# A change to a kernel

A Trainium2 kernel in raw Bass. Each change is traced through the code before it is run; then its result is given, and at the end why.

## The inputs

From the reference program:

~~~python
D_MODEL = 1024
BATCH = 1
SEQ = 512
DEPTH = 1
DEC_BATCH = 8
DEC_SEQ = 8
PAST_LEN = 4096
PAGE_SIZE = 128
N_HEADS = 8
HEAD_K = D_MODEL // N_HEADS
HEAD_V = D_MODEL // N_HEADS
QK_WIDTH = N_HEADS * HEAD_K
V_WIDTH = N_HEADS * HEAD_V
QKV_WIDTH = 2 * QK_WIDTH + V_WIDTH
SHORT_CONV = 4
CHUNK = 64
CONF_WIDTH = D_MODEL
CONF_KERNEL = 31
D_FF = 4 * D_MODEL
EPS = 1e-6
IN_WIDTH = QKV_WIDTH + 2 * N_HEADS + V_WIDTH + 2 * CONF_WIDTH + 2 * D_MODEL
kernel_name = 'hybrid_gdn_conformer_step'
_drawn_inputs = setup_inputs
def setup_inputs(seed: int = 0) -> dict:
    key = jax.random.key(seed)
    ks = jax.random.split(key, 24)
    nrm = jax.random.normal
    x_prompt = nrm(ks[0], (BATCH, SEQ, D_MODEL), jnp.float32)
    x_sample = nrm(ks[1], (DEC_BATCH, DEC_SEQ, D_MODEL), jnp.float32)
    state_delta = nrm(ks[2], (DEPTH, DEC_BATCH, N_HEADS, HEAD_K, HEAD_V), jnp.float32) * HEAD_K ** -0.5
    state_qkv_conv = nrm(ks[3], (DEPTH, DEC_BATCH, SHORT_CONV - 1, QKV_WIDTH), jnp.float32)
    state_conf_conv = nrm(ks[4], (DEPTH, DEC_BATCH, CONF_KERNEL - 1, CONF_WIDTH), jnp.float32)
    w_in = nrm(ks[5], (DEPTH, D_MODEL, IN_WIDTH), jnp.float32) * D_MODEL ** -0.5
    conv_qkv_w = nrm(ks[6], (DEPTH, SHORT_CONV, QKV_WIDTH), jnp.float32) * SHORT_CONV ** -0.5
    a_log = jnp.log(jax.random.uniform(ks[7], (DEPTH, N_HEADS), jnp.float32, 1.0, 16.0))
    dt = jnp.exp(jax.random.uniform(ks[8], (DEPTH, N_HEADS), jnp.float32, np.log(1e-3), np.log(1e-1)))
    dt_bias = dt + jnp.log(-jnp.expm1(-dt))
    delta_norm_g = 1.0 + 0.1 * nrm(ks[9], (DEPTH, HEAD_V), jnp.float32)
    conf_dw_w = nrm(ks[10], (DEPTH, CONF_KERNEL, CONF_WIDTH), jnp.float32) * CONF_KERNEL ** -0.5
    conf_dw_b = 0.02 * nrm(ks[11], (DEPTH, CONF_WIDTH), jnp.float32)
    conf_ln_g = 1.0 + 0.1 * nrm(ks[12], (DEPTH, CONF_WIDTH), jnp.float32)
    conf_ln_b = 0.02 * nrm(ks[13], (DEPTH, CONF_WIDTH), jnp.float32)
    w_out = nrm(ks[14], (DEPTH, D_MODEL, D_MODEL), jnp.float32) * D_MODEL ** -0.5
    g_pre_mix = 1.0 + 0.1 * nrm(ks[15], (DEPTH, D_MODEL), jnp.float32)
    g_post_mix = 1.0 + 0.1 * nrm(ks[16], (DEPTH, D_MODEL), jnp.float32)
    g_pre_ffn = 1.0 + 0.1 * nrm(ks[17], (DEPTH, D_MODEL), jnp.float32)
    g_post_ffn = 1.0 + 0.1 * nrm(ks[18], (DEPTH, D_MODEL), jnp.float32)
    w_up = nrm(ks[19], (DEPTH, D_MODEL, D_FF), jnp.float32) * D_MODEL ** -0.5
    w_down = nrm(ks[20], (DEPTH, D_FF, D_MODEL), jnp.float32) * D_FF ** -0.5
    return {'x_prompt': x_prompt, 'x_sample': x_sample,
            'state_delta': state_delta, 'state_qkv_conv': state_qkv_conv,
            'state_conf_conv': state_conf_conv,
            'w_in': w_in, 'conv_qkv_w': conv_qkv_w, 'a_log': a_log, 'dt_bias': dt_bias,
            'delta_norm_g': delta_norm_g, 'conf_dw_w': conf_dw_w, 'conf_dw_b': conf_dw_b,
            'conf_ln_g': conf_ln_g, 'conf_ln_b': conf_ln_b, 'w_out': w_out,
            'g_pre_mix': g_pre_mix, 'g_post_mix': g_post_mix, 'g_pre_ffn': g_pre_ffn,
            'g_post_ffn': g_post_ffn, 'w_up': w_up, 'w_down': w_down}
def setup_inputs(seed=0):
    import zlib
    import numpy as np
    out = dict(_drawn_inputs(seed))
    spreads = {}
    factors = {'conf_ln_b': 5.136}
    for name, (base, spread) in spreads.items():
        noise = np.random.default_rng([zlib.crc32(name.encode()), seed]).standard_normal(out[name].shape)
        drawn = base * np.exp(spread * noise) if base else spread * noise
        out[name] = jnp.asarray(drawn.astype(out[name].dtype))
    for name, factor in factors.items():
        out[name] = (out[name] * factor).astype(out[name].dtype)
    return out
~~~

## The kernel

This version passes the check below. Parts that the changes do not touch are left out, as marked.

~~~python
from contextlib import ExitStack
import numpy as np
import concourse.bass as bass
import concourse.mybir as mybir
F32 = mybir.dt.float32
F32R = mybir.dt.float32r
BF16 = mybir.dt.bfloat16
ACT = mybir.ActivationFunctionType
ALU = mybir.AluOpType
P = 128
D = 1024
H = 8
KB = D // P
# ... lines 14 to 16 left out
TOK = SEQ + SMP
HALF = TOK // 2
TILES = SEQ // P
QK_TAPS, CF_TAPS = 4, 31
EXT = SEQ + QK_TAPS - 1
EXS = LS + QK_TAPS - 1
GXT = SEQ + CF_TAPS - 1
GXS = LS + CF_TAPS - 1
EPS = 1e-6
BIG = 1e30
FFN_GROUPS = 4
# ... lines 28 to 34 stand in the diff
LEVELS_S = 3
Z, GA, GB, CA, CB, Q, K, V = range(8)
FIRST = {0: CA, 1: CB, 2: Q, 3: K, 4: V}
MIDDLE = {0: Q, 1: K, 2: V, 3: CA, 4: CB, 5: Z, 6: GA}
LAST = {0: Z, 1: GA, 2: GB, 3: GB, 4: GB, 5: GB, 6: GB, 7: GB, 8: GB, 9: GB}
# ... lines 40 to 46 left out
W_BUF = ((0, 1, 0, 1, 2), (0, 1, 0, 1, 0, 1, 2), (0, 1) * 5)
RAW_BACK, RAW_BACK_LAST = (3, 3, 3, 7, 4, 4, 4), (3, 3, 3, 7, 4, 4, 4, 4, 4, 4)
W_BACK, W_BACK_LAST = (3, 3, 2, 2, 2, 2, 7), (3, 3) + (2,) * 8
OUT_RAW = (18, 18, 18, 10)
OUT_BANKS = (2, 3, 0, 1)
# ... lines 52 to 59 stand in the diff
OFF, _o = {}, 0
for _n, _w in _LAYOUT:
    OFF[_n] = (_o, _o + _w)
    _o += _w
CONSTS = _o
WIDE = OFF["big"][0]
PARAMS = ["pre_mix", "post_mix", "pre_ffn", "post_ffn", "ln_g", "ln_b", "delta_g"]
TAPW = 3 * QK_TAPS + CF_TAPS + 1
HALO = 3 * NS * (QK_TAPS - 1) + NS * (CF_TAPS - 1)
def build(nc, x_t, w_all, w_log, log_par, consts, params, taps, halos, s_in,
          y_out, s_prompt, s_sample, qkv_rows, conf_rows):
    with ExitStack() as ctx:
        def sb(name, width, dt=F32):
            return ctx.enter_context(nc.sbuf_tensor(name, [P, width], dt))
        def sem(name):
            return ctx.enter_context(nc.semaphore(name))
        names = [("kn", TOK), ("qn", TOK), ("eg", TOK), ("dm", TOK), ("db", TOK), ("at", TOK),
# ... lines 77 to 82 left out
                 ("us", SMP), ("cs0", SMP), ("cs1", SMP), ("sig", TOK), ("zs", TOK)]
        work_at = -(-nc.sbuf_base // 32) * 32
# ... lines 85 to 91 left out
        xt = nc.alloc_sbuf_tensor_at("xt", [P, KB, TOK], F32, offset=work_at)
        f_hi = nc.alloc_sbuf_tensor_at("f_hi", [P, KB, TOK], F32R, offset=work_at + 4 * KB * TOK)
        f_lo = nc.alloc_sbuf_tensor_at("f_lo", [P, KB, TOK], F32R, offset=work_at + 8 * KB * TOK)
        f_tmp = nc.alloc_sbuf_tensor_at("f_tmp", [P, 4, TOK], F32, offset=work_at + 12 * KB * TOK)
        w_more = [nc.alloc_sbuf_tensor_at(f"w_more{i}", [P, 2, KB, P], F32R, offset=work_at + 4 * at_)
# ... lines 97 to 103 stand in the diff
        conf_at = -(-nc.sbuf_base // 32) * 32
        conf = blocks("conf")
        p_hi = nc.alloc_sbuf_tensor_at("p_hi", [P, KB, TOK], F32R, offset=conf_at)
        p_lo = nc.alloc_sbuf_tensor_at("p_lo", [P, KB, TOK], F32R, offset=gate_at)
        raw = ctx.enter_context(nc.sbuf_tensor("raw", [P, RING, KB, P], F32))
        w_hi = ctx.enter_context(nc.sbuf_tensor("w_hi", [P, 3, KB, P], F32R))
        w_lo = ctx.enter_context(nc.sbuf_tensor("w_lo", [P, 3, KB, P], F32R))
# ... lines 111 to 120 left out
        csum = sb("csum", TOK)
        ps = ctx.enter_context(nc.psum_tensor("ps", [P, 8, 512], F32))
        mask_at = sum(w for _, w in names[:[nm for nm, _ in names].index("u")])
        mask_in = work[:, mask_at:mask_at + CONSTS - WIDE]
        inv, log_rows = v["zs"], v["vt"][0:2 * H, 0:TOK]
        def con(nm, rows=P):
            a, b = OFF[nm]
            return cst[0:rows, a:b] if b <= WIDE else masks[0:rows, a - WIDE:b - WIDE]
# ... lines 129 to 134 left out
        def pcol(nm, k):
            a = PARAMS.index(nm) * KB + k
            return par[:, a:a + 1]
# ... lines 138 to 141 left out
        def g2(i):
            return ps[:, 4 + i:6 + i, 0:HALF]
        def two(ap):
            return ap.rearrange("p (a b) -> p a b", a=2)
# ... lines 146 to 157 left out
        def half_ps(h):
            return ps[:, h, 0:HALF]
# ... lines 160 to 178 left out
        G, GAM, EGAM, KOF, BETA = range(5)
# ... lines 180 to 186 left out
        y_stored = sem("y_stored")
        w_high, w_low, job_done = sem("w_high"), sem("w_low"), sem("job_done")
        act_read = sem("act_read")
        dve_read = sem("dve_read")
# ... lines 191 to 194 left out
        squares, sums, scale = sem("squares"), sem("sums"), sem("scale")
# ... lines 196 to 220 left out
        var_ps, xc_pair = sem("var_ps"), sem("xc_pair")
        ln_scale, ln_scaled, b_silu, b_gated = sem("ln_scale"), sem("ln_scaled"), sem("b_silu"), sem("b_gated")
        mixed = sem("mixed")
        y_sq, y_sum, ms_ps, ms_scale = sem("y_sq"), sem("y_sum"), sem("ms_ps"), sem("ms_scale")
# ... lines 225 to 231 stand in the diff
        def first(n):
            return isinstance(n, int) and n == 0
        def n_is(n, i):
            return isinstance(n, int) and n == i
# ... lines 236 to 254 left out
        def landed_out(m, off):
            return 16 * (2 * (m - 8) + OUT_RAW[(off + 2) % RING] + off // RING + 1)
        def w_buf(n, j):
            return W_BUF[0 if first(n) else 2 if last(n) else 1][j]
# ... lines 259 to 264 stand in the diff
            b = {0: 2, 3: 0, 4: 1}[off] if n_is(m, 8) else \
                (2, None, 0, 1)[off] if n_is(m, 9) and off < 4 else off % 2
            return w_hi[:, b], w_lo[:, b]
        def half_of(ap, h):
            return ap[:, h * HALF:(h + 1) * HALF]
        def out_ps(i):
            return half_ps(OUT_BANKS[i % 4])
        def lead_ps(j, h):
# ... lines 273 to 278 stand in the diff
            nm = ("c4", "extq", "extk", "extv", "qc", "kc", "vc", "gext")[k]
            return v[nm][:, 0:TOK]
        mid_sum, out_sum = sem("mid_sum"), sem("out_sum")
        o_log, f_square, tmi_ready = sem("o_log"), sem("f_square"), sem("tmi_ready")
        masks_landed, pair_sums = sem("masks_landed"), sem("pair_sums")
        y_ready_p, out_scaled_p = sem("y_ready_p"), sem("out_scaled_p")
        out_gained = sem("out_gained")
# ... lines 286 to 288 left out
        def _(sp):
            def proj_weights(n, j):
                at = base(n) + j
                if first(n):
                    if j == 4:
                        sp.wait_ge(w_high, 1)
                        sp.wait_ge(w_low, 1)
                else:
                    back = RAW_BACK_LAST[j] if last(n) else RAW_BACK[j]
                    sp.wait_ge(w_high, at - back + 1)
                    sp.wait_ge(w_low, at - back + 1)
# ... lines 300 to 302 left out
            def weights(m, off):
                j = 8 * m + off
                r = (off + 2) % RING
                sp.wait_ge(w_high, j - RING + 1)
                sp.wait_ge(w_low, j - RING + 1)
# ... lines 308 to 369 left out
            with sp.Fori(2, H) as n:
# ... lines 371 to 374 left out
            sp.wait_ge(head_out, H + 1)
            for h in range(2):
                sp.dma_start(xt[:, :, h * HALF:(h + 1) * HALF],
                             x_t[:, :, h * HALF:(h + 1) * HALF]).then_inc(x_again[h], 16)
# ... lines 379 to 391 stand in the diff
        @block.tensor
        def _(pe):
            mm = nc.tensor.matmul
            def segment(m, off, i, hi, lo, waits=None, free=()):
                if i == 0:
                    pe.wait_ge(w_high, 8 * m + off + 1)
                    pe.wait_ge(w_low, 8 * m + off + 1)
# ... lines 399 to 401 left out
                u, l_ = weight(m, off)
                for k in (2 * i, 2 * i + 1):
                    if waits:
                        pe.wait_ge(waits[0], waits[1] + k + 1)
                    for p3, (a, b) in enumerate(((u, hi), (l_, hi), (u, lo))):
                        for h in range(2):
                            r = mm(ps[:, 2 * w + h, 0:HALF], a[:, k],
                                   b[:, k, h * HALF:(h + 1) * HALF],
                                   start=k == 0 and p3 == 0, stop=k == KB - 1 and p3 == 2)
                if i == 3:
                    r.then_inc(job_done, 2)
            def dense(n, s):
                done = sum(spread(n)[:s])
                for i in range(done, done + spread(n)[s]):
                    j, r = divmod(i, PASS_MM)
                    if first(n):
                        j += 2
                    h, r = divmod(r, PASS_MM // 2)
                    k, p3 = divmod(r, 3)
                    at, w = base(n) + j, w_buf(n, j)
                    if r == 0:
                        if h == 0:
                            pe.wait_ge(w_high, at + 1)
                            pe.wait_ge(w_low, at + 1)
                        if last(n) and j == 8:
                            pe.wait_ge(ln_scaled, KB)
                        elif last(n) and j == 9:
                            pe.wait_ge(act_read, 2 * at - 3 + h)
                        else:
                            pe.wait_ge(act_read, 2 + h if first(n) and j == 2 else 2 * at - 1 + h)
# ... lines 432 to 436 left out
                    if r == PASS_MM // 2 - 1:
                        t.then_inc(job_done, 1)
            def half_mm(dst, m, off, h, k):
                u, l_ = weight(m, off)
# ... lines 441 to 444 left out
            def ones_half(dst, src):
                return mm(dst, con("ones"), src, start=True, stop=True)
            def ones_sum(dst, src, start=True, stop=True):
                for h in range(2):
                    r = mm(dst[:, h], con("ones"), src[:, h * HALF:(h + 1) * HALF],
                           start=start, stop=stop)
                return r
            def raw_job(j):
                pe.wait_ge(w_high, j + 1)
# ... lines 454 to 487 left out
            def phase(n):
                gdn, proj = not first(n), not last(n)
                segs = 0
                for s in range(32):
# ... lines 492 to 626 left out
                    if s == (30 if last(n) else 31):
                        pe.wait_ge(o_sq, n)
                        pe.wait_ge(o_read, 2 * n)
                        ones_sum(g2(2), v["gk"]).then_inc(o_sums, 1)
                    if last(n) and s == 13:
                        pe.wait_ge(csum_done, H + 1)
                        ones_sum(job_ps(1), csum).then_inc(mu_ps, 1)
# ... lines 634 to 644 left out
            def out_job(i, ks):
                h, j = divmod(i, H)
                if ks[0] == 0:
                    if h == 0:
                        pe.wait_ge(w_high, OUT_JOB0 + j + 1)
                        pe.wait_ge(w_low, OUT_JOB0 + j + 1)
                    pe.wait_ge(act_read, 125 + i)
# ... lines 652 to 655 left out
                if ks[-1] == KB - 1:
                    r.then_inc(job_done, 1)
# ... lines 658 to 661 left out
            for i in range(2, 2 * H):
                out_job(i, range(KB))
                if i == H:
                    pe.wait_ge(y_sum, H)
                    ones_half(half_ps(4), half_of(csum, 0)).then_inc(ms_ps, 1)
            def lead():
                for j in range(LEAD):
                    pe.wait_ge(w_high, FFN_JOB0 + j + 1)
                    pe.wait_ge(w_low, FFN_JOB0 + j + 1)
                    pe.wait_ge(act_read, 141 + j)
                    for k in range(KB):
# ... lines 673 to 675 left out
                        if j == 0 and k == 3:
                            pe.wait_ge(y_sum, 2 * H)
                            ones_half(half_ps(5), half_of(csum, 1)).then_inc(ms_ps, 1)
                    r.then_inc(job_done, 1)
                pe.wait_ge(act_read, 144)
                for k in range(KB):
                    pe.wait_ge(in_ready, 32 + k + 1)
                    for j in range(LEAD):
                        r = half_mm(lead_ps(j, 1), 9, j, 1, k)
                        if k == KB - 1:
                            r.then_inc(job_done, 1)
            def group(gr, tail=False):
                m = 2 * gr + 9
                if first(gr):
                    lead()
                for j in range(LEAD if first(gr) else 0, 8):
# ... lines 692 to 710 stand in the diff
            out = []
            for j in range(10 if last(n) else PER):
                if half_slot(n, j, 1) + 1 != s:
                    continue
                if last(n):
                    out += [(n, j + 2)] if j < 8 else []
                elif j < 4:
                    out.append((n, j + 2))
                elif j < 6:
# ... lines 720 to 738 left out
        def _(act):
            A = nc.scalar.activation
            def log_exp():
                act.preload_act_table_set("natural_log_exp_and_others")
            def proj_split(n, j):
                act.wait_ge(raw_landed[raw_slot(n, j)], landed(n, j))
                if first(n):
                    if j in (2, 3):
                        act.wait_ge(job_done, 2 * (j - 1))
                else:
                    act.wait_ge(job_done, 2 * (base(n) + j - w_back(n, j) + 1))
                nc.scalar.copy(w_hi[:, w_buf(n, j)], raw[:, raw_slot(n, j)]).then_inc(w_high, 1)
            OUT_FREE = {1: (var_ps, 1), 2: (ln_scale, 2), 3: (job_done, 126), 4: (job_done, 128), 5: (o_sums, H),
                        7: (states_stored, 32 * H)}
            LEAD_FREE = {0: (job_done, 137), 1: (head_out, H + 2), 2: (job_done, 140), 3: (job_done, 141)}
            def split(m, off):
                act.wait_ge(raw_landed[(off + 2) % RING], landed_out(m, off))
# ... lines 756 to 761 stand in the diff
                    act.wait_ge(job_done, 16 * m + 2 * off - 2)
                nc.scalar.copy(weight(m, off)[0], raw[:, (off + 2) % RING]).then_inc(w_high, 1)
            act.sem_inc(o_log, 1)
            act.wait_ge(par_landed, 16)
            for k in range(KB):
                if k % 2 == 0:
                    act.wait_ge(x_landed[k // 2], 16)
                A(p_hi[:, k], xt[:, k], ACT.Copy, scale=pcol("pre_mix", k)).then_inc(raw_high, 1)
# ... lines 770 to 772 left out
            for k in range(4):
                A(o_a[:, 2 * k:2 * k + 2], xt[:, 2 * k:2 * k + 2], ACT.Square).then_inc(squares, 1)
            proj_split(0, 2)
            log_exp()
            act.wait_ge(consts_landed, 16)
            act.wait_ge(sums, 1)
            A(two(inv), g2(0), ACT.Ln, scale=1.0 / D, bias=con("eps")).then_inc(scale, 1)
            act.wait_ge(scale, 1)
            A(inv, inv, ACT.Exp, scale=-0.5).then_inc(scale, 1)
            for k in range(KB):
                act.wait_ge(x_scaled, k + 1)
                A(in_hi[:, k], o_a[:, k], ACT.Copy, scale=pcol("pre_mix", k)).then_inc(high_ready, 1)
                if k == 4:
                    act.wait_ge(pair_read, 1)
                    act.sem_inc(act_read, 2)
                    act.wait_ge(pair_read, 2)
                    A(v["sig"], v["sig"], ACT.Sigmoid).then_inc(act_read, 2)
            def logits():
                sc = v["um"][:, 200:440]
                lp = g(3)[:, 0:80].rearrange("p (t c) -> p t c", t=5)
                log_exp()
                act.wait_ge(log_landed, 32)
                A(sc[:, 160:168], lpar[:, H:2 * H], ACT.Exp)
# ... lines 796 to 800 left out
                A(sc[:, 80:120], sc[:, 40:80], ACT.Exp, scale=-1.0).then_inc(log_act, 1)
                act.wait_ge(log_act, 3)
                A(sc[:, 120:160], sc[:, 80:120], ACT.Ln, bias=1.0).then_inc(log_act, 1)
            def decay_exps():
                act.wait_ge(log_dve, 5)
                A(cols[:, 80:120], g(2)[:, 0:40], ACT.Exp).then_inc(cols_ready, 1)
                A(cols[:, 120:160], g(2)[:, 64:104], ACT.Exp).then_inc(cols_ready, 1)
# ... lines 808 to 811 left out
            def square_k(n):
                act.wait_ge(act_conv, 3 * n + 2)
                A(v["vt"][:, 0:TOK], v["kc"], ACT.Square).then_inc(kq_sq, 1)
            def square_q():
                A(v["gk"][:, 0:TOK], v["qc"], ACT.Square).then_inc(kq_sq, 1)
            def half_read(n, pos, j, h):
                src, at = dense_ps(n, pos, h), slice(h * HALF, (h + 1) * HALF)
                if j == Z:
                    A(v["zs"][:, at], src, ACT.Silu).then_inc(act_read, 1)
                if j == GA or j == CB:
                    A(v["sig"][:, at], src, ACT.Sigmoid).then_inc(act_read, 1)
# ... lines 823 to 835 left out
            def phase(n):
                gdn = not first(n)
                for s in range(33):
# ... lines 839 to 863 left out
                    if gdn and s == (11 if last(n) else 19):
# ... lines 865 to 868 left out
                        A(dst[:, SEQ:TOK], v["c31"][:, SEQ:TOK], ACT.Identity,
                          bias=ct[:, CF_TAPS:CF_TAPS + 1]).then_inc(conf_ready, 1)
# ... lines 871 to 921 left out
                    if s in (22, 24, 26, 28):
                        c = (s - 22) // 2
                        act.wait_ge(u_ps, TILES * n - 3 + c)
                        A(tile(v["u"], c), g(1)[:, 0:P], ACT.Copy,
                          scale=hc[:, 5 * BETA + c:5 * BETA + c + 1]).then_inc(u_ready, 1)
                    if last(n) and s in (24, 26):
                        for k in range(2 * s - 48, 2 * s - 44):
                            act.wait_ge(ln_scaled, k + 1)
                            A(conf[:, k], conf[:, k], ACT.Silu, scale=pcol("ln_g", k),
                              bias=pcol("ln_b", k)).then_inc(b_silu, 1)
                    if s == 25:
                        act.wait_ge(us_ps, n)
                        A(smw(v["u"]), g(2)[0:SMP, 0:P], ACT.Copy,
                          scale=hc[0:SMP, 5 * BETA + 4:5 * BETA + 5]).then_inc(us_ready, 1)
# ... lines 936 to 964 left out
            def o_factor(h):
                A(half_of(v["vc"], h), g2(2)[:, h], ACT.Ln, scale=1.0 / P, bias=con("eps")).then_inc(o_log, 1)
                act.wait_ge(o_log, H + 1 + h)
                A(g2(2)[:, h], half_of(v["vc"], h), ACT.Exp, scale=-0.5).then_inc(o_scale, 1)
            def mid_factor(h):
                act.wait_ge(ms_ps, h + 1)
                A(half_of(o_a[:, 7], h), half_ps(4 + h), ACT.Ln, scale=1.0 / D,
                  bias=con("eps")).then_inc(ms_scale, 1)
                act.wait_ge(ms_scale, 2 * h + 1)
                A(half_ps(4 + h), half_of(o_a[:, 7], h), ACT.Exp, scale=-0.5).then_inc(ms_scale, 1)
            def mid_high(k, h):
                act.wait_ge(mid_ready, 8 * h + k + 1)
                A(half_of(in_hi[:, k], h), half_of(conf[:, k], h), ACT.Copy,
                  scale=pcol("pre_ffn", k)).then_inc(high_ready, 1)
            def out_read(i):
                h, j = divmod(i, H)
                act.wait_ge(job_done, 129 + i)
                if i >= 4:
                    act.wait_ge(y_sum, i - 3)
                A(y_square(i), out_ps(i), ACT.Square).then_inc(y_sq, 1)
                A(half_of(gate[:, j], h), out_ps(i), ACT.Copy, scale=pcol("post_mix", j)).then_inc(act_read, 1)
            act.wait_ge(job_done, 127)
# ... lines 987 to 993 left out
            split(8, 3)
            o_factor(1)
            act.wait_ge(job_done, 128)
            half_read(H, 9, GB, 1)
            split(8, 4)
            log_exp()
            for i in range(H):
                for k in range(2 * i, min(2 * i + 2, KB)):
                    mixed_high(k, 1)
                if i < 3:
                    split(8, 5 + i)
# ... lines 1005 to 1007 left out
            for i in range(H + 1, 2 * H):
                if i in (H + 1, H + 2, H + 4, H + 5):
                    split(9, {H + 1: 0, H + 2: 1, H + 4: 2, H + 5: 3}[i])
# ... lines 1011 to 1014 left out
            def lead_relu(j, h):
                act.wait_ge(job_done, 145 + 3 * h + j)
                A(half_of(relu_at(0, j), h), lead_ps(j, h), ACT.Relu).then_inc(act_read, 1)
            for k in range(KB):
                mid_high(k, 1)
                if k in (0, 3, 5):
                    lead_relu((0, 3, 5).index(k), 0)
            for j in range(LEAD):
                lead_relu(j, 1)
                act.wait_ge(act_read, 148 + j)
                A(f_hi[:, j], relu_at(0, j), ACT.Square).then_inc(f_high, 1)
            def group(gr, tail=False):
                m = 2 * gr + 9
# ... lines 1028 to 1034 stand in the diff
                    act.wait_ge(act_read, 16 * gr + 2 * (73 + j))
                    A(f_hi[:, j], f_tmp[:, j % 2], ACT.Square).then_inc(f_high, 1)
# ... lines 1037 to 1071 stand in the diff
            def tt(out, a, b, op):
                return ve.tensor_tensor(out, a, b, op)
            def stt(out, a, s_, b, op0, op1):
                return ve.scalar_tensor_tensor(out=out, in0=a, scalar=s_, in1=b, op0=op0, op1=op1)
            for e in EXTS:
                ve.memset(e[:, 0:QK_TAPS - 1], 0.0)
            ve.memset(v["gext"][:, 0:CF_TAPS - 1], 0.0)
            ve.memset(csum[:], 0.0).then_inc(csum_done, 1)
# ... lines 1080 to 1083 left out
            def split_first(j):
                dve.wait_ge(w_high, j + 1)
                tt(w_lo[:, j], raw[:, raw_slot(0, j)], w_hi[:, j].bitcast(F32), ALU.subtract).then_inc(w_low_first, 1)
            dve.wait_ge(par_landed, 16)
            for k in range(KB):
                dve.wait_ge(raw_high, k + 1)
                stt(p_lo[:, k], xt[:, k], pcol("pre_mix", k), p_hi[:, k].bitcast(F32),
# ... lines 1091 to 1097 left out
            for k in range(0, KB, 2):
                dve.wait_ge(squares, k // 2 + 1)
                tt(o_a[:, k], o_a[:, k], o_a[:, k + 1], ALU.add).then_inc(pair_sums, 1)
                if k % 4:
                    dve.wait_ge(pair_sums, k // 2 + 1)
                    tt(o_a[:, k - 2], o_a[:, k - 2], o_a[:, k], ALU.add).then_inc(quad_sums, 1)
            dve.wait_ge(masks_landed, 16)
            ve.tensor_copy(masks[:], mask_in)
            dve.wait_ge(scale, 2)
            for k in range(KB + 1):
                if k < KB:
                    tt(o_a[:, k], xt[:, k], inv, ALU.mult).then_inc(x_scaled, 1)
# ... lines 1110 to 1113 left out
                if k == 3:
                    for j, dst in enumerate((v["c4"], v["sig"])):
                        dve.wait_ge(job_done, 2 * j + 2)
                        tt(two(dst), job_ps(j), two(inv), ALU.mult).then_inc(pair_read, 1)
                if k == 6:
                    dve.wait_ge(log_raw, 1)
                    tt(two(log_rows), g2(2)[0:2 * H], two(inv[0:2 * H]), ALU.mult).then_inc(log_scaled, 1)
# ... lines 1121 to 1123 left out
            def logits():
# ... lines 1125 to 1128 left out
                tt(r3(sc[:, 0:40]), lp[:, :, H:2 * H], lpar[:, 0:H].unsqueeze(1).to_broadcast([P, 5, H]),
                   ALU.add).then_inc(log_dve, 1)
# ... lines 1131 to 1318 left out
            def phase(n):
                gdn = not first(n)
                if gdn:
                    if isinstance(n, int):
                        src = cols[:].rearrange("p (a h) -> p a h", h=H)[:, :, n - 1:n]
                    else:
                        src = cols[:].rearrange("p (a h) -> p a h", h=H)[:, :, bass.ds(n - 1, 1)]
# ... lines 1326 to 1368 left out
            def last_head(h):
                o, t_ = half_of(o_a[:, H - 1], h), half_of(v["sig"], h)
                dve.wait_ge(o_scale, H + h)
                tt(t_, o, g2(2)[:, h], ALU.mult).then_inc(o_scaled, 1)
                dve.wait_ge(o_scaled, H + h)
                dve.wait_ge(zs_ready, H + 1)
                stt(o, t_, pcol("delta_g", 0), half_of(v["zs"], h), ALU.mult, ALU.mult).then_inc(head_out, 1)
# ... lines 1376 to 1378 left out
                tt(c_, c_, o, ALU.add).then_inc(mixed, 1)
            def y_add(i):
# ... lines 1381 to 1384 left out
                if j == 0:
                    ve.tensor_copy(half_ps(6), y_square(i)).then_inc(y_sum, 1)
                else:
                    tt(half_of(csum, h) if j == H - 1 else half_ps(6), half_ps(6), y_square(i),
                       ALU.add).then_inc(y_sum, 1)
            def mid(k, h):
                if k == 0:
                    dve.wait_ge(ms_scale, 2 * h + 2)
                    dve.wait_ge(x_again[h], 16)
                    dve.wait_ge(act_read, 136 + 8 * h)
                if k or h:
                    dve.wait_ge(mid_ready, 8 * h + k)
                tt(half_ps(7), half_of(gate[:, k], h), half_ps(4 + h), ALU.mult).then_inc(y_scaled, 1)
                dve.wait_ge(y_scaled, 8 * h + k + 1)
                tt(half_of(conf[:, k], h), half_ps(7), half_of(xt[:, k], h), ALU.add).then_inc(mid_ready, 1)
            def mid_low(k, h):
                dve.wait_ge(high_ready, 24 + 8 * h + k + 1)
                stt(half_of(in_lo[:, k], h), half_of(conf[:, k], h), pcol("pre_ffn", k),
                    half_of(in_hi[:, k], h).bitcast(F32), ALU.mult, ALU.subtract).then_inc(in_ready, 1)
# ... lines 1404 to 1423 left out
            for i in range(H + 5, 2 * H):
                y_add(i)
            for k in range(KB):
                mid(k, 1)
# ... lines 1428 to 1434 stand in the diff
                    dve.wait_ge(f_square, 8 * gr + 3 + j)
                    dve.wait_ge(f_high, 8 * gr + 1 + j)
                    tt(f_lo[:, j], f_tmp[:, 2 + j % 2], f_hi[:, j].bitcast(F32),
                       ALU.subtract).then_inc(f_ready, 1)
                    if first(gr) and j == LEAD:
                        dve.wait_ge(y_sum, 2 * H)
# ... lines 1441 to 1463 stand in the diff
            def tt(out, a, b, op):
                return gp.tensor_tensor(out, a, b, op)
            def proj_split(n, j):
                pool.wait_ge(w_high, base(n) + j + 1)
                w = w_buf(n, j)
                tt(w_lo[:, w], raw[:, raw_slot(n, j)], w_hi[:, w].bitcast(F32), ALU.subtract).then_inc(w_low, 1)
            def split(m, off):
                pool.wait_ge(w_high, 8 * m + off + 1)
                hi, lo = weight(m, off)
                tt(lo, raw[:, (off + 2) % RING], hi.bitcast(F32), ALU.subtract).then_inc(w_low, 1)
            def gate_b(k, h=None):
                pool.wait_ge(b_silu, k + 1)
                pool.wait_ge(act_read, 2 * (base(H) + 2 + k) + (1 + h if h is not None else 2))
                c_, g_ = (conf[:, k], gate[:, k]) if h is None else (half_of(conf[:, k], h), half_of(gate[:, k], h))
                tt(c_, c_, g_, ALU.mult).then_inc(b_gated, 1)
            pool.wait_ge(w_low_first, 2)
            pool.sem_inc(w_low, 2)
# ... lines 1481 to 1483 left out
            def level(n, l):
# ... lines 1485 to 1489 left out
                if l == STEPS:
                    r = tt(pr(v["db"]), pr(v["at"]), bc(con("strict")), ALU.mult)
# ... lines 1492 to 1496 left out
            def phase(n):
                gdn, proj = not first(n), not last(n)
                if gdn:
                    pool.wait_ge(hc_ready, n)
                    tt(pr(v["dm"]), bc(con("tri")), hcol(G), ALU.mult)
                    tt(sm(v["dm"]), con("tri_s", SMP), hcol_s(G, SMP), ALU.mult).then_inc(gtri_ready, 1)
                    tt(pr(v["qk"]), bc(con("big")), hcol(GAM), ALU.add)
                    tt(sm(v["qk"]), con("big_s", SMP), hcol_s(GAM, SMP), ALU.add).then_inc(gm_ready, 1)
                for s in range(33):
# ... lines 1506 to 1511 left out
                    if j == GA:
                        pool.wait_ge(act_read, 2 * (base(n) + pos) + 2)
                        tt(v["zs"], v["zs"], v["sig"], ALU.mult).then_inc(zs_ready, 1)
# ... lines 1515 to 1560 left out
                    if gdn and s == (12 if last(n) else 20):
                        pool.wait_ge(conf_ready, n)
                        if isinstance(n, int):
                            src = conf[:, n - 1]
                        else:
                            src = conf[:, bass.ds(n - 1, 1)].rearrange("p a b -> p (a b)")
                        pool.wait_ge(csum_done, n)
                        tt(csum[:], csum[:], src, ALU.add).then_inc(csum_done, 1)
# ... lines 1569 to 1573 left out
                    if s == 6:
                        pool.wait_ge(c1_ready, n)
                        tt(pr(u_r), bc(con("ident")), pr(c_r[0].bitcast(F32)), ALU.subtract)
                        tt(v["us"][0:SMP], con("ident", SMP)[:, 0:SMP], c_s[0][0:SMP], ALU.subtract).then_inc(u0_ready, 1)
# ... lines 1578 to 1584 left out
                    if s == 19:
                        pool.wait_ge(t_ready, LEVELS * n)
                        tt(pr(v["um"]), pr(t_r.bitcast(F32)), bc(con("ident")), ALU.subtract).then_inc(tmi_ready, 1)
                    if s == 22:
                        pool.wait_ge(kd_ready, 2 * n)
                        tt(v["um"][:, 0:NS * SMP].rearrange("p (q t) -> p q t", q=NS),
                           sm(v["kn"], P).unsqueeze(1).to_broadcast([P, NS, SMP]),
                           con("colm").rearrange("p (q t) -> p q t", q=NS), ALU.mult).then_inc(kdm_ready, 1)
                    if s == 26:
                        pool.wait_ge(us_ready, n)
                        tt(v["um"][0:SMP, :].rearrange("p (q c) -> p q c", q=NS),
                           smw(v["u"]).unsqueeze(1).to_broadcast([SMP, NS, P]),
                           con("rowm", SMP).unsqueeze(2).to_broadcast([SMP, NS, P]),
# ... lines 1598 to 1614 left out
            with pool.Fori(2, H) as n:
                phase(n)
            phase(H)
            pool.wait_ge(in_ready, 8 + KB - 1)
            split(8, 3)
            gate_b(7, 1)
            for off in range(4, 10):
                split(8, off) if off < 8 else split(9, off - 8)
# ... lines 1623 to 1658 stand in the diff
    same = a // LS == b // LS
    out = np.zeros((P, CONSTS), np.float32)
    def put(nm, value, at=0):
        o = OFF[nm][0] + at
        out[:value.shape[0], o:o + value.shape[1]] = value
# ... lines 1664 to 1681 left out
    put("eps", np.full((P, 1), EPS))
    put("eps128", np.full((P, 1), P * EPS))
# ... lines 1684 to 1715 left out
    for gr in range(FFN_GROUPS):
# ... lines 1717 to 1747 left out
    y, sp, ss, qr, cr = (np.asarray(res[k + "_out"]) for k, _ in _OUTS)
# ... lines 1749 to 1755 left out
~~~

## The check

Each version is built for the chip and then run in the instruction-level simulator with its race detector on. The run must end, and the outputs must be finite and agree with the reference within bounds. A version can fail by a data race, a semaphore race, a deadlock, NaN or inf, wrong values, a read of memory that it has not written, or a refusal by the build. The simulator fills memory that was never written with NaN and refuses most reads of bytes that still belong to an earlier tile.

## Change 1, to the kernel above

~~~diff
--- before.py
+++ after.py
@@ -28,7 +28,7 @@
 PROJ_JOBS = 8 * H
 OUT_JOB0 = PROJ_JOBS
 FFN_JOB0 = PROJ_JOBS + H
-JOBS = FFN_JOB0 + FFN_GROUPS * 2 * H
+LAST_M = 8 + 2 * FFN_GROUPS
 RING = 4
 LEVELS = 7
 STEPS = LEVELS + 1
@@ -52,8 +52,8 @@
 LEAD_BANKS = ((2, 3, 0), (1, 4, 6))
 MORE_AT = (11328, 14080, 4608, 6656, 8704, 16128)
 LEAD = 3
-POOL_BLOCKS = (0, 1, 2)
-STORE_ORDER = (3, 4, 0, 5, 6, 1, 7, 2)
+POOL_BLOCKS = (0, 1)
+STORE_ORDER = (range(8), (2, 3, 0, 4, 5, 1, 6, 7))
 _LAYOUT = [("ident", P), ("ones", P), ("tri", P), ("suf", P), ("tri_s", SMP), ("suf_s", SMP),
            ("eps", 1), ("eps128", 1), ("big", P), ("big_s", SMP), ("lvl", LEVELS * P),
            ("lvl_s", LEVELS_S * SMP), ("strict", P), ("colm", NS * SMP), ("rowm", NS)]
@@ -97,7 +97,10 @@
                   for i, at_ in enumerate(MORE_AT)]
         def blocks(name, dt=F32):
             return ctx.enter_context(nc.sbuf_tensor(name, [P, KB, TOK], dt))
+        in_at = -(-nc.sbuf_base // 32) * 32
         in_hi, in_lo = blocks("in_hi", F32R), blocks("in_lo", F32R)
+        w_last = [nc.alloc_sbuf_tensor_at(f"w_last{i}", [P, 2, KB, P], F32R, offset=in_at + 8 * KB * P * i)
+                  for i in range(4)]
         o_a = blocks("o_a")
         gate_at = -(-nc.sbuf_base // 32) * 32
         gate = blocks("gate")
@@ -225,7 +228,7 @@
         y_scaled, mid_ready = sem("y_scaled"), sem("mid_ready")
         mid_sq, ms2_ps, ms2_log = sem("mid_sq"), sem("ms2_ps"), sem("ms2_log")
         f_ready, f_high = sem("f_ready"), sem("f_high")
-        out_sq, ms3_ps, var3, ms3_log = sem("out_sq"), sem("ms3_ps"), sem("var3"), sem("ms3_log")
+        out_sq, ms3_ps, ms3_log = sem("out_sq"), sem("ms3_ps"), sem("ms3_log")
         expo, out_scale, out_scaled, y_ready = sem("expo"), sem("out_scale"), sem("out_scaled"), sem("y_ready")
         def last(n):
             return isinstance(n, int) and n == H
@@ -259,6 +262,13 @@
         def w_back(n, j):
             return W_BACK_LAST[j] if last(n) else W_BACK[j]
         def weight(m, off):
+            if n_is(m, LAST_M) and off >= 4:
+                return w_last[off - 4][:, 0], w_last[off - 4][:, 1]
+            if n_is(m, LAST_M) and off == 1:
+                return w_more[5][:, 0], w_more[5][:, 1]
+            if n_is(m, LAST_M):
+                b = (2, None, 0, 1)[off]
+                return w_hi[:, b], w_lo[:, b]
             if n_is(m, 8) and off in (1, 2, 5, 6, 7) or n_is(m, 9) and off == 1:
                 t_ = w_more[(None, 0, 1, None, None, 2, 3, 4)[off] if n_is(m, 8) else 5]
                 return t_[:, 0], t_[:, 1]
@@ -273,6 +283,8 @@
             return half_ps(LEAD_BANKS[h][j])
         def y_square(i):
             return o_a[:, i % 4, 0:HALF]
+        def out_square(i):
+            return gate[:, (0, 2, 6, 7)[i % 4], 0:HALF]
         def relu_at(gr, j):
             return o_a[:, 6] if first(gr) and j == 2 else f_tmp[:, j % 2]
         def xc_squares(k):
@@ -379,13 +391,14 @@
             with sp.Fori(9, 9 + 2 * FFN_GROUPS) as m:
                 for off in range(8):
                     weights(m, off)
-            for k in STORE_ORDER:
-                if k in POOL_BLOCKS:
-                    sp.wait_ge(y_ready_p, POOL_BLOCKS.index(k) + 1)
-                else:
-                    sp.wait_ge(y_ready, k + 1 - len(POOL_BLOCKS))
-                sp.dma_start(y_out[:, k], o_a[:, k]).then_inc(y_stored, 16)
-            sp.wait_ge(y_stored, 16 * KB)
+            for h in range(2):
+                for i, k in enumerate(STORE_ORDER[h]):
+                    if h and k in POOL_BLOCKS:
+                        sp.wait_ge(y_ready_p, POOL_BLOCKS.index(k) + 1)
+                    else:
+                        sp.wait_ge(y_ready, KB + k - len(POOL_BLOCKS) + 1 if h else k + 1)
+                    sp.dma_start(half_of(y_out[:, k], h), half_of(o_a[:, k], h)).then_inc(y_stored, 16)
+            sp.wait_ge(y_stored, 32 * KB)
             sp.wait_ge(crows_stored, 16 * H)
             sp.wait_ge(qrows_stored, 16 * H)
             sp.wait_ge(states_stored, 32 * H)
@@ -692,19 +705,43 @@
                     free = [(dve_read, 8 * gr + 7 + j)] if j < 2 else [(act_read, 16 * gr + 2 * (72 + j - 1))]
                     for i in range(4):
                         segment(m, j, i, in_hi, in_lo, free=free)
+                if tail:
+                    return
                 for j in range(8):
                     free = [(act_read, 16 * gr + 2 * (79 + j))] if j < 2 else [(dve_read, 8 * gr + 8 + j - 1)]
                     for i in range(4):
                         segment(m + 1, j, i, f_hi, f_lo, waits=(f_ready, 8 * gr) if j == 0 else None, free=free)
-                    if tail and j == 0:
-                        pe.wait_ge(mid_sum, 8)
-                        ones_sum(g2(0), csum).then_inc(ms2_ps, 1)
+            def down_job(i):
+                h, j = divmod(i, H)
+                u, l_ = weight(LAST_M, j)
+                if h == 0:
+                    pe.wait_ge(w_high, 8 * LAST_M + j + 1)
+                    pe.wait_ge(w_low, 8 * LAST_M + j + 1)
+                if i < 4:
+                    pe.wait_ge(act_read, 206 + i // 2 * 2)
+                else:
+                    pe.wait_ge(dve_read, 8 * FFN_GROUPS + i - 3)
+                for k in range(KB):
+                    if i == 0:
+                        pe.wait_ge(f_ready, 8 * FFN_GROUPS - 7 + k)
+                    for p3, (a, b) in enumerate(((u, f_hi), (l_, f_hi), (u, f_lo))):
+                        r = mm(half_ps(i % 4), a[:, k], half_of(b[:, k], h), start=k == 0 and p3 == 0,
+                               stop=k == KB - 1 and p3 == 2)
+                r.then_inc(job_done, 1)
             group(0)
             with pe.Fori(1, FFN_GROUPS - 1) as gr:
                 group(gr)
             group(FFN_GROUPS - 1, tail=True)
-            pe.wait_ge(out_sum, 8)
-            ones_sum(g2(2), gate[:, 5]).then_inc(ms3_ps, 1)
+            for i in range(2 * H):
+                down_job(i)
+                if i == 1:
+                    pe.wait_ge(mid_sum, 8)
+                    ones_sum(g2(0), csum).then_inc(ms2_ps, 1)
+                if i == H:
+                    pe.wait_ge(out_sum, H)
+                    ones_half(half_ps(4), half_of(gate[:, 5], 0)).then_inc(ms3_ps, 1)
+            pe.wait_ge(out_sum, 2 * H)
+            ones_half(half_ps(5), half_of(gate[:, 5], 1)).then_inc(ms3_ps, 1)
         def splits(n, s):
             if first(n):
                 return {20: [(0, 3)], 22: [(0, 4)], 24: [(1, 0)], 28: [(1, 1)]}.get(s, [])
@@ -756,6 +793,8 @@
                 if n_is(m, 8):
                     if off in OUT_FREE:
                         act.wait_ge(OUT_FREE[off][0], OUT_FREE[off][1])
+                elif n_is(m, LAST_M):
+                    act.wait_ge(job_done, (252, 252, 254, 256, 256, 256, 256, 256)[off])
                 elif n_is(m, 9) and off in LEAD_FREE:
                     act.wait_ge(LEAD_FREE[off][0], LEAD_FREE[off][1])
                 else:
@@ -1028,7 +1067,12 @@
                 for j in range(LEAD if first(gr) else 0, 8):
                     if first(gr) and j == LEAD:
                         split(m, 4)
-                    split(m, j + 2)
+                    if tail and j >= 6:
+                        split(LAST_M, 2 * j - 12)
+                        if j == 6:
+                            split(LAST_M, 1)
+                    else:
+                        split(m, j + 2)
                     act.wait_ge(job_done, 32 * gr + 2 * (73 + j))
                     act.wait_ge(f_square, 8 * gr + j + 1)
                     A(two(f_tmp[:, j % 2]), job_ps(j % 2), ACT.Relu).then_inc(act_read, 2)
@@ -1037,35 +1081,40 @@
                     if tail:
                         if j >= 2:
                             act.wait_ge(mid_sum, j - 1)
-                        A(v[("sig", "zs")[j % 2]], conf[:, j], ACT.Square).then_inc(mid_sq, 1)
+                        A(gate[:, 6 + j % 2], conf[:, j], ACT.Square).then_inc(mid_sq, 1)
+                if tail:
+                    return
                 for j in range(8):
-                    if not (tail and j >= 6):
-                        split(m + 1, j + 2)
-                    if tail and j == 2:
-                        log_exp()
-                        act.wait_ge(ms2_ps, 1)
-                        A(two(gate[:, 1]), g2(0), ACT.Ln, scale=1.0 / D, bias=con("eps")).then_inc(ms2_log, 1)
-                        act.wait_ge(ms2_log, 1)
-                        A(gate[:, 2], gate[:, 1], ACT.Exp, scale=-2.0).then_inc(ms2_log, 1)
-                    if tail:
-                        act.wait_ge(dve_read, 8 * gr + 9 + j)
-                        if j >= 2:
-                            act.wait_ge(out_sum, j - 1)
-                        else:
-                            act.wait_ge(mid_sum, 7 + j)
-                        A(v[("sig", "zs")[j % 2]], o_a[:, j], ACT.Square).then_inc(out_sq, 1)
-                        if j in POOL_BLOCKS:
-                            act.wait_ge(out_sq, j + 1)
-                            A(o_a[:, j], o_a[:, j], ACT.Copy, scale=pcol("post_ffn", j)).then_inc(out_gained, 1)
+                    split(m + 1, j + 2)
             group(0)
             with act.Fori(1, FFN_GROUPS - 1) as gr:
                 group(gr)
             group(FFN_GROUPS - 1, tail=True)
-            log_exp()
-            act.wait_ge(var3, 1)
-            A(gate[:, 3], gate[:, 3], ACT.Ln, scale=1.0 / D, bias=con("eps")).then_inc(ms3_log, 1)
-            act.wait_ge(expo, 1)
-            A(gate[:, 4], gate[:, 4], ACT.Exp, scale=-1.0).then_inc(out_scale, 1)
+            def out_factor(h):
+                act.wait_ge(ms3_ps, h + 1)
+                A(half_of(gate[:, 3], h), half_ps(4 + h), ACT.Ln, scale=1.0 / D).then_inc(ms3_log, 1)
+                act.wait_ge(ms3_log, h + 1)
+                A(half_ps(4 + h), half_of(gate[:, 3], h), ACT.Exp, scale=-0.5).then_inc(out_scale, 1)
+            for i in range(2 * H):
+                h, j = divmod(i, H)
+                if i < 5:
+                    split(LAST_M, 3 + i)
+                if i == 2:
+                    act.wait_ge(ms2_ps, 1)
+                    A(two(gate[:, 1]), g2(0), ACT.Square, scale=1.0 / D, bias=con("eps")).then_inc(ms2_log, 1)
+                    log_exp()
+                act.wait_ge(dve_read, 8 * FFN_GROUPS + i + 1)
+                act.wait_ge(out_sum, i - 3) if i >= 4 else act.wait_ge(mid_sum, 8)
+                A(out_square(i), half_of(o_a[:, j], h), ACT.Square).then_inc(out_sq, 1)
+                if h and j in POOL_BLOCKS:
+                    act.wait_ge(out_sq, i + 1)
+                    A(half_of(o_a[:, j], 1), half_of(o_a[:, j], 1), ACT.Copy,
+                      scale=pcol("post_ffn", j)).then_inc(out_gained, 1)
+                if i == H:
+                    out_factor(0)
+            out_factor(1)
+            act.wait_ge(out_scale, 2)
+            A(half_of(gate[:, 4], 1), half_ps(5), ACT.Copy).then_inc(expo, 1)
         @block.vector
         def _(dve):
             ve = nc.vector
@@ -1428,7 +1477,7 @@
                 if k:
                     mid_low(k - 1, 1)
             mid_low(KB - 1, 1)
-            def group(gr):
+            def group(gr, tail=False):
                 for j in range(8):
                     dve.wait_ge(act_read, 148 + j if first(gr) and j < LEAD else 16 * gr + 2 * (73 + j))
                     tt(f_tmp[:, 2 + j % 2], relu_at(gr, j), relu_at(gr, j), ALU.mult).then_inc(f_square, 1)
@@ -1441,23 +1490,50 @@
                         for k in range(KB):
                             ve.memset(o_a[:, k], 0.0).then_inc(dve_read, 1)
                         dve.wait_ge(dve_read, KB)
+                if tail:
+                    return
                 for j in range(8):
                     dve.wait_ge(job_done, 32 * gr + 2 * (81 + j))
                     tt(two(o_a[:, j]), two(o_a[:, j]), job_ps(j % 2), ALU.add).then_inc(dve_read, 1)
             group(0)
-            with dve.Fori(1, FFN_GROUPS) as gr:
+            with dve.Fori(1, FFN_GROUPS - 1) as gr:
                 group(gr)
-            dve.wait_ge(ms2_log, 2)
-            dve.wait_ge(ms3_ps, 1)
-            tt(two(gate[:, 3]), g2(2), two(gate[:, 2]), ALU.mult).then_inc(var3, 1)
-            dve.wait_ge(ms3_log, 1)
-            stt(gate[:, 4], gate[:, 3], 0.5, gate[:, 1], ALU.mult, ALU.add).then_inc(expo, 1)
-            dve.wait_ge(out_scale, 1)
-            for i, k in enumerate(range(len(POOL_BLOCKS), KB)):
-                tt(o_a[:, k], o_a[:, k], gate[:, 4], ALU.mult).then_inc(out_scaled, 1)
-                dve.wait_ge(out_scaled, i + 1)
-                stt(o_a[:, k], o_a[:, k], pcol("post_ffn", k), conf[:, k], ALU.mult,
+            group(FFN_GROUPS - 1, tail=True)
+            def out_add(i):
+                h, j = divmod(i, H)
+                o = half_of(o_a[:, j], h)
+                dve.wait_ge(job_done, 257 + i)
+                tt(o, o, half_ps(i % 4), ALU.add).then_inc(dve_read, 1)
+            def square_add(i):
+                h, j = divmod(i, H)
+                dve.wait_ge(out_sq, i + 1)
+                if i:
+                    dve.wait_ge(out_sum, i)
+                if j == 0:
+                    dve.wait_ge(ms2_log, 1)
+                    stt(half_ps(6), half_of(gate[:, 1], h), EPS * D / P, out_square(i), ALU.mult,
+                        ALU.add).then_inc(out_sum, 1)
+                else:
+                    tt(half_of(gate[:, 5], h) if j == H - 1 else half_ps(6), half_ps(6), out_square(i),
+                       ALU.add).then_inc(out_sum, 1)
+            def out_block(k, h):
+                o = half_of(o_a[:, k], h)
+                done = k if h == 0 else KB + k - len(POOL_BLOCKS)
+                dve.wait_ge(out_scale, h + 1)
+                if done:
+                    dve.wait_ge(y_ready, done)
+                tt(half_ps(7), o, half_ps(4 + h), ALU.mult).then_inc(out_scaled, 1)
+                dve.wait_ge(out_scaled, done + 1)
+                stt(o, half_ps(7), pcol("post_ffn", k), half_of(conf[:, k], h), ALU.mult,
                     ALU.add).then_inc(y_ready, 1)
+            for i in range(2 * H):
+                out_add(i)
+                for k in {H + 1: (0,), H + 2: (1, 2), H + 3: (3, 4), H + 4: (5, 6), H + 5: (7,)}.get(i, ()):
+                    out_block(k, 0)
+                for q in {0: (), 1: (), 2: (), 3: range(4)}.get(i, (i,)):
+                    square_add(q)
+            for k in range(len(POOL_BLOCKS), KB):
+                out_block(k, 1)
         @block.gpsimd
         def _(pool):
             gp = nc.gpsimd
@@ -1623,36 +1699,37 @@
             def group(gr, tail=False):
                 m = 2 * gr + 9
                 for j in range(8):
-                    split(m, j + 2)
+                    if tail and j >= 6:
+                        split(LAST_M, 2 * j - 12)
+                        if j == 6:
+                            split(LAST_M, 1)
+                    else:
+                        split(m, j + 2)
                     if tail:
                         pool.wait_ge(mid_sq, j + 1)
-                        src = v[("sig", "zs")[j % 2]]
+                        src = gate[:, 6 + j % 2]
                         if j:
                             pool.wait_ge(mid_sum, j)
                             tt(csum[:], csum[:], src, ALU.add).then_inc(mid_sum, 1)
                         else:
                             gp.tensor_copy(csum[:], src).then_inc(mid_sum, 1)
+                if tail:
+                    return
                 for j in range(8):
-                    if not (tail and j >= 6):
-                        split(m + 1, j + 2)
-                    if tail:
-                        pool.wait_ge(out_sq, j + 1)
-                        src = v[("sig", "zs")[j % 2]]
-                        if j:
-                            pool.wait_ge(out_sum, j)
-                            tt(gate[:, 5], gate[:, 5], src, ALU.add).then_inc(out_sum, 1)
-                        else:
-                            gp.tensor_copy(gate[:, 5], src).then_inc(out_sum, 1)
+                    split(m + 1, j + 2)
             group(0)
             with pool.Fori(1, FFN_GROUPS - 1) as gr:
                 group(gr)
             group(FFN_GROUPS - 1, tail=True)
-            pool.wait_ge(out_scale, 1)
+            for off in range(3, 8):
+                split(LAST_M, off)
+            pool.wait_ge(expo, 1)
             pool.wait_ge(out_gained, len(POOL_BLOCKS))
             for i, k in enumerate(POOL_BLOCKS):
-                tt(o_a[:, k], o_a[:, k], gate[:, 4], ALU.mult).then_inc(out_scaled_p, 1)
+                o = half_of(o_a[:, k], 1)
+                tt(o, o, half_of(gate[:, 4], 1), ALU.mult).then_inc(out_scaled_p, 1)
                 pool.wait_ge(out_scaled_p, i + 1)
-                tt(o_a[:, k], o_a[:, k], conf[:, k], ALU.add).then_inc(y_ready_p, 1)
+                tt(o, o, half_of(conf[:, k], 1), ALU.add).then_inc(y_ready_p, 1)
 def shape_constants():
     i, j = np.indices((P, P))
     a, b = np.indices((SMP, SMP))
~~~

### Trace

1. The diff, in order.
 - `JOBS` goes and `LAST_M = 8 + 2 * 4 = 16` arrives. `POOL_BLOCKS` shrinks to (0, 1), and `STORE_ORDER` becomes two orders.
 - `w_last`: four F32R tensors laid over `in_hi`/`in_lo` from `in_at`.
 - Semaphore `var3` goes.
 - `weight` gains cases for m = 16; `out_square` uses gate blocks 0, 2, 6, 7.
 - SP stores half blocks.
 - PE: the last down projection becomes 16 half jobs in banks 0-3, with sums in banks 4 and 5.
 - ACT: new free counts, `mid_sq` into gate 6/7, squares by half, `out_factor`, a copy to `gate[:, 4]`.
 - DVE: `out_add`, `square_add` (bank 6), `out_block` (bank 7). Pool: reordered splits, two half blocks.

2. Does `w_last` stay inside its host? One tensor is 2*8*128*4 = 8192 bytes, and the stride `8 * KB * P` is also 8192, so the four take 32768. With TOK = 512 + 64 = 576, `in_hi` and `in_lo` take 2*18432 = 36864. The overlay fits. Their last readers are the up jobs of m = 15. `job_done` gains 2 per job, so after (15, 7) it is 2*(120+8) = 256, which is the free count for offsets 4 to 7. Pool's low half follows `w_high`, so it inherits that wait.

3. The other buffers for m = 16. Offset 0 takes buffer 2, whose last printed use is (9, 0), long before 252. Offset 2 takes buffer 0, last read by (15, 6): 2*127 = 254, matching. Offset 3 takes buffer 1, read by (15, 7): 256, matching. Offset 1 takes `w_more[5]` at word 16128, exactly where `f_tmp` ends (12*8*576/4 gives 13824 words, plus 4*576 = 16128). The old squares went to `v["sig"]`/`v["zs"]`, whose position in the work area cannot be totalled here; they now go to gate 0, 2, 6 and 7, so no printed tail access goes through `v["sig"]`/`v["zs"]`.

4. Are splits still in index order? ACT's tail does (15,2) to (15,7) for j = 0..5, then (16,0), (16,1) at j = 6, (16,2) at j = 7, then (16,3) to (16,7) for i = 0..4. Pool has the same sequence. `down_job` waits `8 * LAST_M + j + 1` = 129 + j, right. `landed_out(16, 0)` has 2*8 + 0 + 1 = 17 beside OUT_RAW; the old (15, 8) had 14 + 2 + 1 = 17. Ring reuse: (16,4), index 132, needs `w_low` 129, which Pool gives at its j = 6 before any wait on later ACT work. (16,7) needs 132, given by Pool after (16,3), which ACT splits at i = 0. No cycle appears there.

5. Banks 0-3. The relu of group 3, job j, brings `act_read` to 194 + 2j: 206 at j = 6 (banks 0, 1) and 208 at j = 7 (banks 2, 3). Down jobs 0, 1 wait 206 and 2, 3 wait 208. `dve_read` is 8 after the zeroing and 32 after three groups; `out_add(i)` makes it 33 + i. Job 4 waits 33 and job 15 waits 44, that is `out_add(11)`, the previous user of bank 3. `out_add(i)` waits 257 + i, and the jobs add one each after 256. `f_ready` 25 + k starts from 24. All agree.

6. Does the square chain lock? DVE adds 0, 1, 2, 3 before `square_add(0..3)`. `square_add(0)` needs `ms2_log` 1 from ACT at i = 2, which needs `ms2_ps` after down job 1 and `mid_sum` 8 from Pool's tail. ACT at i = 2 has waited only for `out_add(1)`, so it arrives. ACT at i = 4 overwrites gate 0 after `out_sum` 1, its reader. PE after job 8 waits `out_sum` 8; jobs 0-7 suffice. ACT at i = 8 needs `dve_read` 41, from job 8, issued before PE's wait. `out_block(0, 0)` at DVE i = 9 needs `out_scale` 1, from ACT at i = 8. The chain moves.

7. Gate reuse: gate 0, 2, 6, 7 were last read by `mid`, and each such read precedes a `mid_ready` that ACT waited for in `mid_high`. For i < 4, `mid_sum` 8 closes Pool's reads of 6 and 7. `ones_half(half_ps(4))` overwrites the ms2 sum, but `out_sum` 8 follows `ms2_log` 1, after ACT read both banks.

8. Values. The old factor is exp(-(0.5 ln(S/(D v²) + eps) + ln v)) = 1/sqrt(S/D + eps v²). Now `gate[:, 1]` = (sum/D + eps)² = v², equal on all partitions. Adding v²*EPS*D/P before a sum over 128 partitions gives EPS*D*v², and `scale=1.0 / D` gives eps v². `exp(-0.5 ln)` finishes it. Same formula, and the dropped eps bias is accounted for.

9. Operands. `out_block` reads one PSUM tensor per instruction: `half_ps(4 + h)`, then `half_ps(7)`. `square_add` reads only bank 6. The Trainium skill's PSUM page says a second PSUM input would read as zeros; none occurs. Pool reads only `gate[:, 4]` in SBUF.

10. Stores. Half 0 waits `y_ready` k + 1. Half 1, k = 2, waits 8 + 2 - 2 + 1 = 9, and `out_block(2, 1)` starts from `done` = 8. k = 7 ends at 14 on both sides. Pool blocks wait `y_ready_p` 1 and 2; `out_gained` reaches 2 from i = 8 and 9, after each square's completion. 16 stores of 16 make 256 = `32 * KB`.

11. Bank 5 at the end: `A(half_of(gate[:, 4], 1), half_ps(5), ACT.Copy)` runs after `out_scale` 2, and DVE's `out_block(2, 1)` reads the same `half_ps(5)` after the same count. Nothing orders those two. Both only read and no later write to bank 5 exists, so no bytes can differ. The PSUM page, however, counts ScalarE and VectorE reads of one bank and quadrant as a collision. Whether the check's detector flags two reads is not shown by any printed line. This stays an open hazard.

12. Was `JOBS` used in a line left out? No printed line names it; the left-out lines cannot be judged.

13. Forecast: counts, buffers, formula and progress all close. The riskiest new memory access is the `w_last` overlay, closed by the 256 in `act.wait_ge(job_done, (252, 252, 254, 256, 256, 256, 256, 256)[off])`. The one doubt is the unordered pair of reads in bank 5, which would be a bank conflict if reads are counted. As a race normally needs a write, a pass is somewhat likelier.

Verdict before the run: it passes the check (chance of passing: 59 in 100).

### Result

The version failed with a data race.

~~~text
PsumBankConflict: PSUM bank conflict (core 0): DVE READ(ps) and the earlier Activation READ(ps) both use PSUM bank 5, partitions 0-31, and nothing orders them: the earlier instruction is Activation instruction #830 and engine DVE is only synchronized with Activation instructions through #829.
Prior Instruction I-7109 : ACT Activation wait:S[out_scale]>=2 out=[dt.float32@gate_set+2592:[[4608, 128], [1, 288]]] in=[dt.float32@ps_set+2560:[[4096, 128], [1, 288]], 0, 1, 0] func=ActivationFunctionType.Copy  update:S[expo]++1
Current Instruction I-8624 : DVE TensorTensor wait:S[y_ready]>=8 out=[dt.float32@ps_set+3584:[[4096, 128], [1, 288]]] in=[dt.float32@o_a_set+1440:[[4608, 128], [1, 288]], dt.float32@ps_set+2560:[[4096, 128], [1, 288]]] op=AluOpType.mult  update:S[out_scaled]++1
~~~

## Trying a fix

Step 11 found this: Activation #830 is the bank 5 copy that increments `expo`; the DVE TensorTensor waiting `y_ready` 8 is `out_block(2, 1)`, synchronized only through #829. The repair can order copy before multiply; a DVE wait on `expo` does so, leaving Pool's copied factor intact.

~~~diff
--- before.py
+++ after.py
@@ -1521,4 +1521,6 @@
                 done = k if h == 0 else KB + k - len(POOL_BLOCKS)
                 dve.wait_ge(out_scale, h + 1)
+                if h:
+                    dve.wait_ge(expo, 1)
                 if done:
                     dve.wait_ge(y_ready, done)
~~~

The copy's completion gives `expo` 1, so every half 1 `out_block` reads bank 5 after it. The copy needs only `out_scale` 2, which DVE does not hold back at that point, so no cycle arises. `expo` has one increment. Bank 4 has no ACT access after `out_scale` 1. What remains is a second fault in the new tail or in left-out lines, which the first message could hide. Chance of passing: 88 in 100.

The patched version passed the check.

The run confirms that the wait on `expo` removes the reported conflict, and nothing behind it showed; the patched version was not run on a chip. The patch cures the fault. DVE gives up only starting its second-half blocks beside ACT's copy, which was the forbidden overlap. The same wait could stand once, before `for k in range(len(POOL_BLOCKS), KB)`; the five repeats after the first are satisfied already.

## Why change 1 failed

The deciding rule stands in the message and in the Trainium skill's PSUM page: two engines on one bank and quadrant must be ordered, reads against reads included. Before the change the factor was in SBUF: ACT wrote `gate[:, 4]`, and DVE and Pool both read it there, so `out_scale` alone released them safely.

A chip would be exposed as well: the page reports ScalarE-read against VectorE-read collisions with error 1004 and wrong data.

The trace in hindsight. Step 11 found the exact pair and wrote "Nothing orders those two", then went wrong with "Both only read and no later write to bank 5 exists, so no bytes can differ." The same step cites the PSUM page's collision rule; that page also says colliding readers mostly get wrong data, so the bytes can differ. Step 13 leans the same way with "As a race normally needs a write". No line printed before the run said that the detector flags two reads, but the PSUM page's rule already spoke against a pass.

Before the run it was enough to see that `expo` is waited on only by Pool and that both engines leave on `out_scale` 2. Step 9's "Pool reads only `gate[:, 4]` in SBUF" is incomplete: Pool also reads `o_a` and `conf`, both SBUF, so the operand conclusion stands. The counts in steps 5 and 10 and the formula in step 8 hold. The patched version passed, so no second fault stood behind this one in the check.

To carry over. When a change lets ScalarE and VectorE both access one PSUM bank and quadrant, require an order between the two accesses, or move one to another bank or quadrant; the absence of a write does not make the pair safe.
